# A change to a kernel

A Trainium2 kernel in Tile for eight cores. Each change is traced through the code before it is run; then its result is given, and at the end why.

## The inputs

From the reference program:

~~~python
D_MODEL = 1024
BATCH = 1
SEQ = 1024
DEPTH = 1
GRID_W = 64
N_HEADS_A = 8
HEAD_DIM = 64
W_ATTN = N_HEADS_A * HEAD_DIM
WIN_H = 8
WIN_W = 16
N_BLOCKS_B = 8
BLOCK_W = 64
W_LRU = N_BLOCKS_B * BLOCK_W
CONV_W = 4
C_LRU = 8.0
SPLITS = (W_ATTN, W_ATTN, W_ATTN, W_ATTN, W_LRU, W_LRU, D_MODEL, D_MODEL)
D_IN = sum(SPLITS)
ALPHA = (2 * DEPTH) ** 0.25
BETA = (8 * DEPTH) ** -0.25
LN_EPS = 1e-5
kernel_name = "hybrid_natten_rglru_deepnorm_encoder"
_drawn_inputs = setup_float32
def setup_float32(seed: int = 0) -> dict:
    key = jax.random.key(0)
    ks = jax.random.split(key, 16)
    f32 = jnp.float32
    D = D_MODEL
    x = jax.random.normal(ks[0], (BATCH, SEQ, D), f32)
    emb_ln_g = 1.0 + 0.01 * jax.random.normal(ks[1], (D,), f32)
    emb_ln_b = 0.01 * jax.random.normal(ks[2], (D,), f32)
    w_in = jax.random.normal(ks[3], (DEPTH, D, D_IN), f32) * D ** -0.5
    rpb = 0.1 * jax.random.normal(ks[4], (DEPTH, N_HEADS_A, 2 * WIN_H - 1, 2 * WIN_W - 1), f32)
    conv_w = jax.random.normal(ks[5], (DEPTH, CONV_W, W_LRU), f32) * CONV_W ** -0.5
    conv_b = 0.01 * jax.random.normal(ks[6], (DEPTH, W_LRU), f32)
    lru_gate_w = jax.random.normal(ks[7], (DEPTH, 2, 2, N_BLOCKS_B, BLOCK_W, BLOCK_W), f32) * BLOCK_W ** -0.5
    lru_gate_b = 0.01 * jax.random.normal(ks[8], (DEPTH, 2, 2, N_BLOCKS_B, BLOCK_W), f32)
    a_c = jax.random.uniform(ks[9], (DEPTH, 2, W_LRU), f32, 0.9, 0.999)
    a_base = a_c ** (1.0 / C_LRU)
    lru_lambda = jnp.log(a_base) - jnp.log1p(-a_base)
    w_branch_attn = jax.random.normal(ks[10], (DEPTH, W_ATTN, D), f32) * (W_ATTN ** -0.5) * BETA
    w_branch_lru = jax.random.normal(ks[11], (DEPTH, W_LRU, D), f32) * (W_LRU ** -0.5) * BETA
    b_merge = 0.01 * jax.random.normal(ks[12], (DEPTH, 2, D), f32)
    w_out = jax.random.normal(ks[13], (DEPTH, D, D), f32) * (D ** -0.5) * BETA
    ln_g = 1.0 + 0.01 * jax.random.normal(ks[14], (DEPTH, D), f32)
    ln_b = 0.01 * jax.random.normal(ks[15], (DEPTH, D), f32)
    return {"x": x, "emb_ln_g": emb_ln_g, "emb_ln_b": emb_ln_b, "w_in": w_in, "rpb": rpb,
            "conv_w": conv_w, "conv_b": conv_b, "lru_gate_w": lru_gate_w, "lru_gate_b": lru_gate_b,
            "lru_lambda": lru_lambda, "w_branch_attn": w_branch_attn, "w_branch_lru": w_branch_lru,
            "b_merge": b_merge, "w_out": w_out, "ln_g": ln_g, "ln_b": ln_b}
def setup_float32(seed=0):
    import zlib
    import numpy as np
    out = dict(_drawn_inputs(seed))
    spreads = {}
    factors = {'emb_ln_g': 5.257,
     'emb_ln_b': 4.091,
     'rpb': 8.0,
     'conv_b': 5.943,
     'lru_gate_b': 64.0,
     'w_branch_attn': 3.997,
     'b_merge': 35.963,
     'ln_g': 33.115,
     'ln_b': 32.956}
    for name, (base, spread) in spreads.items():
        noise = np.random.default_rng([zlib.crc32(name.encode()), seed]).standard_normal(out[name].shape)
        drawn = base * np.exp(spread * noise) if base else spread * noise
        out[name] = __import__('jax').numpy.asarray(drawn.astype(out[name].dtype))
    for name, factor in factors.items():
        out[name] = (out[name] * factor).astype(out[name].dtype)
    return out
def setup_inputs():
    return {k: jnp.asarray(v).astype(jnp.bfloat16) for k, v in setup_float32(0).items()}
~~~

## The kernel

This version passes the check below. Lines that stand in the diff are not repeated here, as marked.

~~~python
import contextlib
import math
import ml_dtypes
import numpy as np
import concourse.bass as bass
import concourse.tile as tile
from concourse import mybir
from concourse.replica_groups import get_cc_xor_peer_info
F32 = mybir.dt.float32
BF = mybir.dt.bfloat16
ACT = mybir.ActivationFunctionType
OP = mybir.AluOpType
# ... lines 13 to 19 stand in the diff
    return {
        "rpb": (None, S8, None, None),
        "conv_w": (None, None, S8),
        "conv_b": (None, S8),
        "lru_gate_w": (None, None, None, S8, None, None),
        "lru_gate_b": (None, None, None, S8, None),
        "lru_lambda": (None, None, S8),
    }
def _mask_tables():
    rows, cols = 16, 64
    rs = np.clip(np.arange(rows) - 4, 0, 8)
    cs = np.clip(np.arange(cols) - 8, 0, 48)
    q = np.zeros((64, rows, cols), np.float32)
    k = np.zeros((64, rows, cols), np.float32)
    for a in range(9):
        q[a] = (rs == a)[:, None]
        kr = np.arange(rows)
        k[a] = np.where((kr >= a) & (kr < a + 8), 0.0, BIG)[:, None]
    for a in range(49):
        q[9 + a] = (cs == a)[None, :]
        kc = np.arange(cols)
        k[9 + a] = np.where((kc >= a) & (kc < a + 16), 0.0, BIG)[None, :]
    q = q.reshape(64, 2, 8, 4, 16)[:, :, ::-1, :, ::-1].transpose(0, 1, 3, 2, 4)
    return np.ascontiguousarray(q.reshape(64, 1024)).astype(ml_dtypes.bfloat16), k.reshape(64, 1024).astype(ml_dtypes.bfloat16)
def _route(arm, r, xor):
    p = get_cc_xor_peer_info(arm.logical, xor)
    return r ^ xor, p.peer_pid, p.peer_routing_id, p.peer_dma_mask
def _split_masks(routes):
    far = [i for i, t in enumerate(routes) if t[3] != 0xFFFF]
    near = [i for i, t in enumerate(routes) if t[3] == 0xFFFF]
    used = 0
    masks = [0] * len(routes)
    for i in far + near:
        n = 0
        for e in range(16):
            if n < 2 and (routes[i][3] >> e) & 1 and not (used >> e) & 1:
                masks[i] |= 1 << e
                used |= 1 << e
                n += 1
        assert n == 2
    return masks
def _ap(t, offset, dims):
    return bass.AP(t, offset, dims)
def kernel(tc, ins, outs):
    nc = tc.nc
# ... lines 65 to 265 stand in the diff
        la = T("la", [128, 1024], F32)
        lq = T("lq", [128, 1024], F32)
# ... lines 268 to 292 stand in the diff
            nc.scalar.activation(lm[:, sl], lm[:, sl], ACT.Ln, bias=epsc[:, 2:3])
            nc.scalar.activation(lm[:, sl], lm[:, sl], ACT.Exp, scale=0.5, bias=epsc[:, 3:4])
            if c == 0:
                nc.vector.memset(lm[:, 0:1], 0.5)
            nc.vector.tensor_tensor(ti[:, sl], ti[:, sl], lm[:, sl], OP.mult)
            init = 0.0 if c == 0 else hl[:, 0:1]
            nc.vector.tensor_tensor_scan(hh[:, sl], la[:, sl], ti[:, sl], init, OP.mult, OP.add)
            if c == 0:
                nc.vector.tensor_copy(hl[:], hh[:, 511:512])
        yt = T("yt", [128, 1024])
        def lru_y(hf):
            sl = HS[hf]
            ps = pm.tile([64, 512], F32, name="mm")
# ... lines 306 to 373 stand in the diff
            sm = wk.tile([128, 1], F32, name="sm")
            nc.scalar.activation(p[:], ps[:], ACT.Exp, bias=mx[:], accum_out=sm[:])
# ... lines 376 to 386 stand in the diff
            for g in range(4):
# ... lines 388 to 417 stand in the diff
            for arm in tc.SwitchCoreId([mybir.EngineType.Pool], n=128):
                r = arm.logical % 8
                routes = [_route(arm, r, xr) for xr in range(8)]
                masks = _split_masks(routes)
                cc.remote_dma_fused([
                    bass.RemoteDMATransfer(dma_engine_mask=m, src=yt[:, dst * 128:(dst + 1) * 128],
                                           dst=bass.Dst(yr[:, r, :], rid=rid, pnc=pnc, write_sem=recv.sem))
                    for (dst, pnc, rid, _), m in zip(routes, masks)])
            cc.wait_inc(recv, 16, acquire=[yr[:]])
        mT = T("mT", [128, 8, 128])
        for hb2 in range(2):
            pa = pm.tile([128, 4, 128], F32, name="mm")
            pb = pm.tile([128, 4, 128], F32, name="mm")
            for m in range(4):
                mc = hb2 * 4 + m
                for r in range(8):
                    nc.tensor.matmul(pb[:, m, :], wab[0:64, r, mc * 128:(mc + 1) * 128], yr[0:64, r, :], start=(r == 0), stop=(r == 7))
                    nc.tensor.matmul(pa[:, m, :], wab[64:128, r, mc * 128:(mc + 1) * 128], yr[64:128, r, :], start=(r == 0), stop=(r == 7))
            t1 = wk.tile([128, 4, 128], F32, name="t1")
            t2 = wk.tile([128, 4, 128], F32, name="t2")
            nc.vector.tensor_tensor(t1[:], pa[:], sg[:, hb2 * 4:hb2 * 4 + 4, :], OP.mult)
            nc.vector.tensor_tensor(t2[:], pb[:], sg[:, 8 + hb2 * 4:12 + hb2 * 4, :], OP.mult)
            nc.vector.tensor_tensor(mT[:, hb2 * 4:hb2 * 4 + 4, :], t1[:], t2[:], OP.add)
        fin = T("fin", [128, 1024])
        pos = []
        st2 = T("st2", [128, 2, 6], F32)
        for n in range(2):
            ps = pm.tile([128, 512], F32, name="mm")
            for k in range(4):
                kc = n * 4 + k
                nc.tensor.matmul(ps[:, k * 128:(k + 1) * 128], ho[:, kc, :], ident[:], start=(k == 0), stop=False, skip_group_check=True)
            for k in range(8):
                nc.tensor.matmul(ps[:], mT[:, k, :], wo[:, k, n * 512:(n + 1) * 512], start=False, stop=(k == 7), skip_group_check=True)
            nc.vector.bn_stats(st2[:, n, :], ps[:])
            pos.append(ps)
        mv2 = T("mv2", [128, 2], F32)
        nc.vector.bn_aggr(mv2[:], st2[:].rearrange("p a b -> p (a b)"))
        rs2 = T("rs2", [128, 1], F32)
        nc.scalar.activation(rs2[:], mv2[:, 1:2], ACT.Ln, bias=epsc[:, 1:2])
        nc.scalar.activation(rs2[:], rs2[:], ACT.Exp, scale=-0.5)
        tn = T("tn", [128, 1024], F32)
        for n in range(2):
            nc.vector.scalar_tensor_tensor(tn[:, HS[n]], pos[n][:], mv2[:, 0:1], lngb[:, 0, HS[n]], OP.subtract, OP.mult)
        for n in range(2):
            nc.vector.scalar_tensor_tensor(fin[:, HS[n]], tn[:, HS[n]], rs2[:], lngb[:, 1, HS[n]], OP.mult, OP.add)
        ga = xall
        with tc.collective(replica_groups=GROUPS, shared_outs=[ga[:]], sems=4) as cc:
            for arm in tc.SwitchCoreId([mybir.EngineType.Pool], n=128):
                r = arm.logical % 8
                if r == 0:
                    cc.wait_entry_barrier(synchronizes=[ga[:]])
                    for n in range(2):
                        cc.wait_inc(cc.sems[2 * n], 3 * 16, acquire=[ga[:, 1:4, HS[n]]])
                        cc.wait_inc(cc.sems[2 * n + 1], 4 * 8, acquire=[ga[:, 4:8, HS[n]]])
                else:
                    _, pnc, rid, mask = _route(arm, r, r)
                    for n in range(2):
                        cc.remote_dma(ga[:, r, HS[n]], fin[:, HS[n]], remote_sem=cc.sems[2 * n + (r >= 4)], pid=pnc, routing_id=rid, dma_engine_mask=mask)
        o3 = out[0].rearrange("(r p) f -> p r f", p=128)
        for arm in tc.SwitchCoreId([mybir.EngineType.SP], n=128):
            if arm.logical % 8 == 0:
                nc.sync.dma_start(o3[:, 0, :], fin[:])
                for n in range(2):
                    nc.sync.dma_start(o3[:, 1:4, HS[n]], ga[:, 1:4, HS[n]])
                    nc.sync.dma_start(o3[:, 4:8, HS[n]], ga[:, 4:8, HS[n]])
~~~

## The check

Each version is built for the chip and then run in the instruction-level simulator with its race detector on. The run must end, and the outputs must be finite and agree with the reference within bounds. A version can fail by a data race, a semaphore race, a deadlock, NaN or inf, wrong values, a read of memory that it has not written, or a refusal by the build. The simulator fills memory that was never written with NaN and refuses most reads of bytes that still belong to an earlier tile. Tile gives a tile its slot at its first write; tiles of one tag take their slots in the order in which the code first writes them, while other ready work may be reordered; a deadlock over slots is found when the kernel is built.

## Change 1, to the kernel above

~~~diff
--- before.py
+++ after.py
@@ -13,7 +13,7 @@
 AX = mybir.AxisListType
 ALPHA = 2.0 ** 0.25
 EPS = 1e-5
-BIG = -32768.0
+BIG = -(2.0 ** 20)
 S8 = ("core_a", "core_b", "hbm")
 GROUPS = [list(range(8))]
 def input_shard_spec():
@@ -65,201 +65,209 @@
     out = outs[0]
     x = ins["x"]
     w_in = ins["w_in"]
+    ET = mybir.EngineType
     def hd(a):
         return a.tensor if isinstance(a, bass.AP) else a
     qm_np, km_np = _mask_tables()
-    ident_d = nc.inline_tensor(np.eye(128).astype(ml_dtypes.bfloat16), name="ident_c")
+    bf = ml_dtypes.bfloat16
+    ident_d = nc.inline_tensor(np.eye(128).astype(bf), name="ident_c")
     qm_d = nc.inline_tensor(qm_np, name="qmask_c")
     km_d = nc.inline_tensor(km_np, name="kmask_c")
+    sel = np.zeros((128, 3, 128), np.float32)
+    sel[4:6, 0] = 1.0
+    sel[0:2, 1] = 1.0
+    sel[:, 2, 0:3] = 1.0
+    sel_d = nc.inline_tensor(sel.reshape(128, 384).astype(bf), name="sel_c")
+    hl6 = np.zeros((6, 2), np.float32)
+    hl6[[0, 1], 0] = -1.0
+    hl6[3, 0] = 1.0
+    hl6[2, 1] = -1.0
+    hl6_d = nc.inline_tensor(hl6, name="hl_c")
     pid = nc.partition_id()
     with contextlib.ExitStack() as es:
         cp = es.enter_context(tc.sbuf_pool(name="const", bufs=1))
         wk = es.enter_context(tc.sbuf_pool(name="work", bufs=2))
-        pm = es.enter_context(tc.psum_pool(name="pmm", bufs=4))
+        pm = es.enter_context(tc.psum_pool(name="pmm", bufs=5))
         pt = es.enter_context(tc.psum_pool(name="ptr", bufs=2))
-        pv = es.enter_context(tc.psum_pool(name="ppv", bufs=2))
+        pv = es.enter_context(tc.psum_pool(name="ppv", bufs=1))
         dp = es.enter_context(tc.tile_pool(name="dram", bufs=1, space=bass.MemoryType.DRAM))
+        es.enter_context(tc.manual_schedule(engines={ET.PE, ET.Activation}))
         def T(name, shape, dt=BF):
             return cp.tile(shape, dt, name=name)
-        ident = T("ident", [128, 128])
-        nc.scalar.dma_start(ident[:], ident_d[:, :])
-        vecs = T("vecs", [32, 128])
-        nc.scalar.dma_start(vecs[0:8, :], ins["emb_ln_g"][:].rearrange("(k p) -> k p", p=128))
-        nc.scalar.dma_start(vecs[8:16, :], ins["emb_ln_b"][:].rearrange("(k p) -> k p", p=128))
-        nc.scalar.dma_start(vecs[16:32, :], ins["b_merge"][0].rearrange("t (k p) -> (t k) p", p=128))
         xall = T("xall", [128, 8, 1024])
         wr = T("wr", [128, 6, 8, 64])
         BASES = [2560, 2048, 512, 1024, 0, 1536]
+        ident2 = T("ident2", [128, 128])
+        ident = ident2[:, :]
+        vecs = T("vecs", [32, 128])
+        selt = T("selt", [128, 3, 128])
+        hlm = T("hlm", [6, 2], F32)
         def xload(t0, n):
             nc.sync.dma_start(xall[:, t0:t0 + n, :], x[0, t0 * 128:(t0 + n) * 128, :].rearrange("(i p) f -> p i f", p=128))
         def wslice(j):
             nc.sync.dma_start(wr[:, j, :, :], w_in[0].rearrange("(k p) c -> p k c", p=128)[:, :, bass.ds(pid * 64 + BASES[j], 64)])
+        nc.scalar.dma_start(ident2[:], ident_d[:, :])
         xload(0, 1)
         xload(1, 1)
+        nc.scalar.dma_start(vecs[0:8, :], ins["emb_ln_g"][:].rearrange("(k p) -> k p", p=128))
+        nc.scalar.dma_start(vecs[8:16, :], ins["emb_ln_b"][:].rearrange("(k p) -> k p", p=128))
+        nc.scalar.dma_start(vecs[16:32, :], ins["b_merge"][0].rearrange("t (k p) -> (t k) p", p=128))
         xload(2, 2)
+        nc.scalar.dma_start(selt[:], sel_d[:, :].rearrange("p (a b) -> p a b", a=3))
+        nc.scalar.dma_start(hlm[:], hl6_d[:, :])
         wslice(0)
         wslice(1)
         xload(4, 2)
         xload(6, 2)
         for j in range(2, 6):
             wslice(j)
+        nc.scalar.preload_act_table_set("natural_log_exp_and_others")
+        warm = T("warm", [128, 512])
+        nc.vector.memset(warm[:], 0.0)
         epsc = T("epsc", [128, 4], F32)
         for c, val in enumerate((EPS, EPS / (ALPHA * ALPHA), 1e-30, math.log(0.5))):
             nc.vector.memset(epsc[:, c:c + 1], val)
-        ones = T("ones", [1, 512])
-        nc.gpsimd.memset(ones[:], 1.0)
         u2 = T("u2", [128, 1027])
         nc.gpsimd.memset(u2[:, 0:2], 0.0)
         nc.gpsimd.memset(u2[:, 1024:1027], 0.0)
         gw = T("gw", [128, 2, 128])
         nc.gpsimd.memset(gw[:], 0.0)
-        lam = T("lam", [128, 1])
-        nc.gpsimd.dma_start(lam[:], ins["lru_lambda"][0].rearrange("a c -> (a c)").unsqueeze(1))
+        bz = T("bz", [128, 8, 6])
+        nc.gpsimd.memset(bz[:], 0.0)
         cw = T("cw", [128, 4])
         for d in range(2):
             nc.gpsimd.dma_start(cw[64 * d:64 * d + 64], _ap(hd(ins["conv_w"]), 0, [[1, 64], [64, 4]]), allow_slow_non_contiguous=True)
+        lam = T("lam", [128, 1])
+        nc.gpsimd.dma_start(lam[:], ins["lru_lambda"][0].rearrange("a c -> (a c)").unsqueeze(1))
         cb = T("cb", [128, 1])
         nc.gpsimd.dma_start(cb[:], _ap(hd(ins["conv_b"]), 0, [[0, 2], [1, 64], [1, 1]]), allow_slow_non_contiguous=True)
         gb = T("gb", [128, 2])
-        for d in range(2):
-            nc.gpsimd.dma_start(gb[64 * d:64 * d + 64], _ap(hd(ins["lru_gate_b"]), 128 * d, [[1, 64], [64, 2]]), allow_slow_non_contiguous=True)
-        for d in range(2):
-            nc.gpsimd.dma_start(gw[64 * d:64 * d + 64, :, 64 * d:64 * d + 64],
-                                ins["lru_gate_w"][0, d, :, 0].rearrange("g d e -> d g e"))
         qT = T("qT", [128, 1024])
         kT = T("kT", [128, 1024])
-        ql = T("ql", [128, 1024])
-        kl = T("kl", [128, 1024])
-        vps = pt.tile([128, 32], BF, name="tr")
-        nc.tensor.transpose(vps[:], vecs[:], ident[0:32, 0:32])
+        def warmup(n):
+            ps = pm.tile([128, 512], F32, name="mm")
+            for _ in range(n):
+                nc.tensor.matmul(ps[:], warm[:, 0:128], warm[:], start=True, stop=True)
+        warmup(6)
         vT = T("vT", [128, 32], F32)
-        nc.vector.tensor_copy(vT[:], vps[:])
-        vB = T("vB", [128, 24])
-        nc.vector.tensor_copy(vB[:, 0:16], vps[:, 0:16])
-        nc.vector.tensor_scalar(vB[:, 16:24], vps[:, 0:8], 0.125, None, OP.mult)
+        vB = T("vB", [128, 16])
         hb = T("hb", [128, 16], F32)
-        nc.vector.tensor_scalar(hb[:], vps[:, 16:32], 0.5, None, OP.mult)
+        def vec_prep():
+            vps = pt.tile([128, 32], BF, name="tr")
+            nc.tensor.transpose(vps[:], vecs[:], ident[0:32, 0:32])
+            nc.vector.tensor_copy(vB[:], vps[:, 0:16])
+            nc.vector.tensor_copy(bz[:, :, 3], vps[:, 8:16])
+            nc.vector.tensor_copy(vT[:], vps[:])
+            nc.vector.tensor_scalar(hb[:], vps[:, 16:32], 0.5, None, OP.mult)
         wf = T("wf", [128, 3, 8, 128])
-        wbr = T("wbr", [1, 3, 128])
+        wrow = T("wrow", [6, 3, 128])
+        shi = T("shi", [6, 3, 128])
+        slo = T("slo", [6, 128], F32)
         def fold_w(c):
             for h in range(2):
                 j = 2 * c + h
-                gcol = vB[:, 16:24] if j == 4 else vB[:, 0:8]
-                nc.gpsimd.tensor_tensor(wf[:, c, :, 64 * h:64 * h + 64], wr[:, j, :, :], gcol.unsqueeze(2).broadcast_to([128, 8, 64]), OP.mult)
-        def bias_row(c):
-            ps = pm.tile([1, 128], F32, name="mm")
+                nc.gpsimd.tensor_tensor(wf[:, c, :, 64 * h:64 * h + 64], wr[:, j, :, :], vB[:, 0:8].unsqueeze(2).broadcast_to([128, 8, 64]), OP.mult)
+        def sums(c):
+            ps = pm.tile([6, 128], F32, name="mm")
             for h in range(2):
                 for k in range(8):
-                    nc.tensor.matmul(ps[:, 64 * h:64 * h + 64], vB[:, 8 + k:9 + k], wr[:, 2 * c + h, k, :], start=(k == 0), stop=(k == 7))
-            if c == 2:
-                nc.vector.tensor_scalar(wbr[:, c, 0:64], ps[:, 0:64], 0.125, None, OP.mult)
-                nc.vector.tensor_copy(wbr[:, c, 64:128], ps[:, 64:128])
-            else:
-                nc.vector.tensor_copy(wbr[:, c, :], ps[:])
+                    nc.tensor.matmul(ps[:, 64 * h:64 * h + 64], bz[:, k, :], wr[:, 2 * c + h, k, :], start=(k == 0), stop=False)
+                for k in range(8):
+                    nc.tensor.matmul(ps[:, 64 * h:64 * h + 64], selt[:, 2, 0:6], wf[:, c, k, 64 * h:64 * h + 64], start=False, stop=(k == 7))
+            nc.vector.tensor_copy(shi[:, c, :], ps[:])
+            nc.vector.tensor_tensor(slo[:], ps[:], shi[:, c, :], OP.subtract)
+            nc.vector.tensor_scalar(slo[:], slo[:], hlm[:, 1:2], None, OP.mult)
+            nc.vector.scalar_tensor_tensor(wrow[:, c, :], shi[:, c, :], hlm[:, 0:1], slo[:], OP.mult, OP.add)
         xT = T("xT", [128, 8, 1024])
         mvs = T("mvs", [128, 8, 2], F32)
         rstd = T("rstd", [128, 8], F32)
+        cols = T("cols", [128, 8, 6])
+        rows6 = T("rows6", [6, 1024])
+        rsb = T("rsb", [128, 1024], F32)
         def stats(t):
             st = wk.tile([128, 2, 6], F32, name="st")
             for c in range(2):
                 nc.vector.bn_stats(st[:, c, :], xall[:, t, c * 512:(c + 1) * 512])
             nc.vector.bn_aggr(mvs[:, t, :], st[:].rearrange("p a b -> p (a b)"))
-        def rst(t0, n):
-            nc.scalar.activation(rstd[:, t0:t0 + n], mvs[:, t0:t0 + n, 1], ACT.Ln, bias=epsc[:, 0:1])
-            nc.scalar.activation(rstd[:, t0:t0 + n], rstd[:, t0:t0 + n], ACT.Exp, scale=-0.5)
-        def norm(t):
-            nc.vector.tensor_scalar(xall[:, t, :], xall[:, t, :], mvs[:, t, 0:1], rstd[:, t:t + 1], OP.subtract, OP.mult)
-        def trans(t):
+        def trans(t, eng):
             tr = pt.tile([128, 8, 128], BF, name="tr")
             for k in range(8):
-                nc.tensor.transpose(tr[:, k, :], xall[:, t, k * 128:(k + 1) * 128], ident[:])
-            nc.scalar.activation(xT[:, :, t * 128:(t + 1) * 128], tr[:], ACT.Copy)
+                nc.tensor.transpose(tr[:, k, :], xall[:, t, k * 128:(k + 1) * 128], ident)
+            dst = xT[:, :, t * 128:(t + 1) * 128]
+            if eng == "act":
+                nc.scalar.activation(dst, tr[:], ACT.Copy)
+            else:
+                nc.vector.tensor_copy(dst, tr[:])
+        HS = [slice(0, 512), slice(512, 1024)]
+        def row_vecs(hf):
+            ts = slice(4 * hf, 4 * hf + 4)
+            lv = wk.tile([128, 4], F32, name="lv")
+            nc.scalar.activation(lv[:], mvs[:, ts, 1], ACT.Ln, bias=epsc[:, 0:1])
+            nc.scalar.activation(rstd[:, ts], lv[:], ACT.Exp, scale=-0.5)
+            nc.scalar.activation(cols[:, ts, 3], lv[:], ACT.Exp, scale=0.5)
+            nc.vector.tensor_copy(cols[:, ts, 0:3:2], mvs[:, ts, 0:1].broadcast_to([128, 4, 2]))
+            nc.vector.tensor_tensor(cols[:, ts, 1], mvs[:, ts, 0], cols[:, ts, 0], OP.subtract)
+            nc.vector.tensor_copy(cols[:, ts, 4], rstd[:, ts])
+            nc.vector.tensor_tensor(cols[:, ts, 5], rstd[:, ts], cols[:, ts, 4], OP.subtract)
+            ps = pt.tile([6, 4, 128], BF, name="tr")
+            for i in range(4):
+                nc.tensor.transpose(ps[:, i, :], cols[:, 4 * hf + i, :], ident)
+            nc.vector.tensor_copy(rows6[:, HS[hf]], ps[:].rearrange("p a b -> p (a b)"))
+            pb = pm.tile([128, 512], F32, name="mm")
+            nc.tensor.matmul(pb[:], selt[0:6, 0, :], rows6[:, HS[hf]], start=True, stop=True)
+            nc.scalar.activation(rsb[:, HS[hf]], pb[:], ACT.Copy)
         def proj(hf, c):
             ps = pm.tile([128, 512], F32, name="mm")
             for k in range(8):
-                nc.tensor.matmul(ps[:], wf[:, c, k, :], xT[:, k, hf * 512:(hf + 1) * 512], start=(k == 0), stop=False)
-            nc.tensor.matmul(ps[:], wbr[:, c, :], ones[:], start=False, stop=True)
+                nc.tensor.matmul(ps[:], wf[:, c, k, :], xT[:, k, HS[hf]], start=(k == 0), stop=False)
             return ps
+        def proj_end(ps, hf, c):
+            nc.tensor.matmul(ps[:], wrow[:, c, :], rows6[:, HS[hf]], start=False, stop=True)
         zb = T("zb", [64, 1024])
         szb = T("szb", [64, 1024])
         za = T("za", [128, 1024])
         sza = T("sza", [128, 1024])
         vTt = T("vTt", [128, 4, 16, 32])
-        def ev_u(hf):
-            sl = slice(hf * 512, (hf + 1) * 512)
-            ps = proj(hf, 0)
-            nc.scalar.activation(u2[0:64, 2 + hf * 512:2 + hf * 512 + 512], ps[64:128, :], ACT.Copy)
-            nc.vector.tensor_copy(u2[64:128, 1 + 512 * (1 - hf):1 + 512 * (1 - hf) + 512], ps[64:128, ::-1])
-            nc.scalar.activation(zb[:, sl], ps[0:64, :], ACT.Copy)
-        def ev_kv(hf):
-            sl = slice(hf * 512, (hf + 1) * 512)
-            ps = proj(hf, 1)
-            nc.scalar.activation(kT[0:64, sl], ps[0:64, :], ACT.Copy)
-            nc.vector.tensor_tensor(kl[0:64, sl], ps[0:64, :], kT[0:64, sl], OP.subtract)
-            for i, (g0, gs, c0, cstep) in enumerate(((0, 3, 0, 32), (1, 1, 8, 16))):
-                src = _ap(ps.tensor, ps[64:128, c0:c0 + 1].offset, [list(ps[64:128, 0:1].ap[0]), [cstep, 2], [64, 8], [1, 32]])
+        def ev_u(ps, hf):
+            sl = HS[hf]
+            nc.vector.tensor_tensor(u2[0:64, 2 + hf * 512:2 + hf * 512 + 512], ps[64:128, :], rsb[64:128, sl], OP.mult)
+            nc.scalar.activation(u2[64:128, 1 + 512 * (1 - hf):1 + 512 * (1 - hf) + 512], u2[0:64, 2 + hf * 512:2 + hf * 512 + 512][:, ::-1], ACT.Copy)
+            nc.vector.tensor_tensor(zb[:, sl], ps[0:64, :], rsb[0:64, sl], OP.mult)
+        def ev_kv(ps, hf):
+            sl = HS[hf]
+            nc.vector.scalar_tensor_tensor(kT[0:64, sl], ps[0:64, :], 0.125, rsb[0:64, sl], OP.mult, OP.mult)
+            pp = list(ps[64:128, 0:1].ap[0])
+            rp = list(rsb[64:128, 0:1].ap[0])
+            for g0, gs, c0, cstep in ((0, 3, 0, 32), (1, 1, 8, 16)):
+                src = _ap(ps.tensor, ps[64:128, c0:c0 + 1].offset, [pp, [cstep, 2], [64, 8], [1, 32]])
+                rsv = _ap(rsb.tensor, rsb[64:128, hf * 512 + c0:hf * 512 + c0 + 1].offset, [rp, [cstep, 2], [64, 8], [1, 32]])
                 dst = (vTt[64:128, 0:4:3, :, :] if gs == 3 else vTt[64:128, 1:3, :, :])[:, :, 8 * hf:8 * hf + 8, :]
-                if i == 0:
-                    nc.scalar.activation(dst, src, ACT.Copy)
-                else:
-                    nc.vector.tensor_copy(dst, src)
-        def ev_qz(hf):
-            sl = slice(hf * 512, (hf + 1) * 512)
-            ps = proj(hf, 2)
+                nc.vector.tensor_tensor(dst, src, rsv, OP.mult)
+        def ev_qz(ps, hf):
+            sl = HS[hf]
             src = ps[0:64, :].rearrange("p (r g c) -> p r g c", g=4, c=16)[:, ::-1, :, ::-1]
+            rsv = rsb[0:64, sl].rearrange("p (r g c) -> p r g c", g=4, c=16)[:, ::-1, :, ::-1]
             dst = qT[0:64, sl].rearrange("p (g r c) -> p r g c", g=4, c=16)
-            nc.scalar.activation(dst, src, ACT.Copy)
-            nc.vector.tensor_tensor(ql[0:64, sl].rearrange("p (g r c) -> p r g c", g=4, c=16), src, dst, OP.subtract)
-            nc.scalar.activation(za[64:128, sl], ps[64:128, :], ACT.Tanh, scale=0.5)
-            nc.vector.scalar_tensor_tensor(sza[64:128, sl], za[64:128, sl], 1.0, ps[64:128, :], OP.add, OP.mult)
-        stats(0)
-        stats(1)
-        rst(0, 2)
-        fold_w(0)
-        bias_row(0)
-        stats(2)
-        stats(3)
-        for t in (0, 1):
-            norm(t)
-            trans(t)
-        rst(2, 2)
-        stats(4)
-        stats(5)
-        for t in (2, 3):
-            norm(t)
-            trans(t)
-        rst(4, 2)
-        ev_u(0)
-        fold_w(1)
-        bias_row(1)
-        fold_w(2)
-        bias_row(2)
-        stats(6)
-        stats(7)
-        for t in (4, 5):
-            norm(t)
-            trans(t)
-        rst(6, 2)
-        for t in (6, 7):
-            norm(t)
-            trans(t)
-        ev_u(1)
+            nc.vector.tensor_tensor(dst, src, rsv, OP.mult)
+            nc.vector.tensor_tensor(za[64:128, sl], ps[64:128, :], rsb[64:128, sl], OP.mult)
         lsm = T("lsm", [128, 6], F32)
-        nc.scalar.activation(lsm[:, 0:1], lam[:], ACT.Abs)
-        nc.scalar.activation(lsm[:, 1:2], lsm[:, 0:1], ACT.Exp, scale=-1.0)
-        nc.scalar.activation(lsm[:, 2:3], lsm[:, 1:2], ACT.Ln, bias=1.0)
-        nc.vector.tensor_scalar(lsm[:, 3:4], lam[:], -1.0, 0.0, OP.mult, OP.max)
-        nc.vector.tensor_tensor(lsm[:, 3:4], lsm[:, 3:4], lsm[:, 2:3], OP.add)
-        nc.vector.tensor_scalar(lsm[:, 4:5], lsm[:, 3:4], -4.0, None, OP.mult)
-        nc.vector.tensor_scalar(lsm[:, 5:6], lsm[:, 3:4], 4.0, None, OP.mult)
         gbh = T("gbh", [128, 2], F32)
-        nc.vector.tensor_scalar(gbh[:], gb[:], 0.5, None, OP.mult)
         cbf = T("cbf", [128, 1], F32)
-        nc.vector.tensor_copy(cbf[:], cb[:])
         dg = T("dg", [128, 4, 128])
-        idb = ident[:].unsqueeze(1).broadcast_to([128, 4, 128])
-        nc.vector.tensor_tensor(dg[0:64], idb[0:64], cw[0:64, :].unsqueeze(2).broadcast_to([64, 4, 128]), OP.mult)
-        nc.vector.tensor_tensor(dg[64:128], idb[64:128], cw[64:128, ::-1].unsqueeze(2).broadcast_to([64, 4, 128]), OP.mult)
+        def lru_consts_act():
+            nc.scalar.activation(lsm[:, 0:1], lam[:], ACT.Abs)
+            nc.scalar.activation(lsm[:, 1:2], lsm[:, 0:1], ACT.Exp, scale=-1.0)
+            nc.scalar.activation(lsm[:, 2:3], lsm[:, 1:2], ACT.Ln, bias=1.0)
+        def lru_consts():
+            nc.vector.tensor_scalar(lsm[:, 3:4], lam[:], -1.0, 0.0, OP.mult, OP.max)
+            nc.vector.tensor_tensor(lsm[:, 3:4], lsm[:, 3:4], lsm[:, 2:3], OP.add)
+            nc.vector.tensor_scalar(lsm[:, 4:5], lsm[:, 3:4], -4.0, None, OP.mult)
+            nc.vector.tensor_scalar(lsm[:, 5:6], lsm[:, 3:4], 4.0, None, OP.mult)
+            nc.vector.tensor_scalar(gbh[:], gb[:], 0.5, None, OP.mult)
+            nc.vector.tensor_copy(cbf[:], cb[:])
+            idb = ident.unsqueeze(1).broadcast_to([128, 4, 128])
+            nc.gpsimd.tensor_tensor(dg[0:64], idb[0:64], cw[0:64, :].unsqueeze(2).broadcast_to([64, 4, 128]), OP.mult)
+            nc.gpsimd.tensor_tensor(dg[64:128], idb[64:128], cw[64:128, ::-1].unsqueeze(2).broadcast_to([64, 4, 128]), OP.mult)
         uc = T("uc", [128, 1024])
         tr_ = T("th_r", [128, 1024], F32)
         ti = T("th_i", [128, 1024], F32)
@@ -268,25 +276,21 @@
         lm = T("lm", [128, 1024], F32)
         hh = T("hh", [128, 1024])
         hl = T("hl", [128, 1], F32)
-        HS = [slice(0, 512), slice(512, 1024)]
-        def lru_a(c):
-            sl = HS[c]
+        def lru_conv(c):
             ps = pm.tile([128, 512], F32, name="mm")
             for j in range(4):
                 nc.tensor.matmul(ps[:], dg[:, j, :], u2[:, c * 512 + j:c * 512 + j + 512], start=(j == 0), stop=(j == 3))
-            nc.vector.tensor_scalar(uc[:, sl], ps[:], cbf[:], None, OP.add)
-            psr = pm.tile([128, 512], F32, name="mm")
-            nc.tensor.matmul(psr[:], gw[:, 0, :], uc[:, sl], start=True, stop=True)
-            nc.scalar.activation(tr_[:, sl], psr[:], ACT.Tanh, scale=0.5, bias=gbh[:, 0:1])
-            psi = pm.tile([128, 512], F32, name="mm")
-            nc.tensor.matmul(psi[:], gw[:, 1, :], uc[:, sl], start=True, stop=True)
-            nc.scalar.activation(ti[:, sl], psi[:], ACT.Tanh, scale=0.5, bias=gbh[:, 1:2])
+            nc.vector.tensor_scalar(uc[:, HS[c]], ps[:], cbf[:], None, OP.add)
+        def lru_gate(c, g, dst):
+            ps = pm.tile([128, 512], F32, name="mm")
+            nc.tensor.matmul(ps[:], gw[:, g, :], uc[:, HS[c]], start=True, stop=True)
+            nc.scalar.activation(dst[:, HS[c]], ps[:], ACT.Tanh, scale=0.5, bias=gbh[:, g:g + 1])
         def lru_b(c):
             sl = HS[c]
             nc.scalar.activation(la[:, sl], tr_[:, sl], ACT.Exp, scale=lsm[:, 4:5], bias=lsm[:, 4:5])
             nc.scalar.activation(lq[:, sl], tr_[:, sl], ACT.Tanh, scale=lsm[:, 5:6], bias=lsm[:, 5:6])
+            nc.scalar.activation(lm[:, sl], la[:, sl], ACT.Square)
             nc.vector.scalar_tensor_tensor(ti[:, sl], ti[:, sl], 1.0, uc[:, sl], OP.add, OP.mult)
-            nc.scalar.activation(lm[:, sl], la[:, sl], ACT.Square)
             nc.vector.scalar_tensor_tensor(lm[:, sl], lm[:, sl], 1.0, lq[:, sl], OP.add, OP.mult)
         def lru_c(c):
             sl = HS[c]
@@ -306,68 +310,64 @@
             nc.tensor.matmul(ps[:], ident[:, 0:64], hh[:, sl], start=True, stop=False)
             nc.tensor.matmul(ps[:], ident[:, 64:128], hh[:, HS[1 - hf]][:, ::-1], start=False, stop=True)
             nc.vector.scalar_tensor_tensor(yt[0:64, sl], ps[:], 0.5, szb[:, sl], OP.mult, OP.mult)
-        lru_a(0)
-        ev_kv(0)
-        lru_a(1)
-        ev_kv(1)
-        lru_b(0)
-        lru_b(1)
-        nc.scalar.activation(szb[:], zb[:], ACT.Tanh, scale=0.5)
-        ev_qz(0)
-        ev_qz(1)
-        nc.vector.scalar_tensor_tensor(szb[:], szb[:], 1.0, zb[:], OP.add, OP.mult)
-        nc.gpsimd.dma_start(qT[64:128, :], qm_d[:, :])
-        nc.gpsimd.dma_start(kT[64:128, :], km_d[:, :])
-        nc.gpsimd.memset(ql[64:128, :], 0.0)
-        nc.gpsimd.memset(kl[64:128, :], 0.0)
+        K0 = [0, 8, 24, 32]
+        KIND = [0, 1, 1, 2]
         PAD = 160
         rpad = dp.tile([1, PAD * 2 + 465], BF, name="rpad")
-        rph = ins["rpb"][0, 0].rearrange("a b -> (a b)").unsqueeze(0)
-        rt = rpad[:, :]
-        nc.sync.dma_start(rpad[:, PAD:PAD + 465], rph)
-        nc.sync.dma_start(_ap(rt.tensor, rt.offset, [[PAD + 465, 2], [1, PAD]]), _ap(rph.tensor, rph.offset, [[0, 2], [1, PAD]]))
         bias = T("bias", [128, 6, 384])
         ub = dp.tile([3, 16, 23 * 32], BF, name="ub")
-        ut = ub[:, :, :]
-        for s in range(3):
-            nc.sync.dma_start(ub[s].rearrange("p (r j) -> p r j", j=32),
-                              _ap(rt.tensor, rt.offset + PAD - 4 * 31 - 8 * s, [[1, 16], [31, 23], [1, 32]]))
-        for R in range(2):
+        def late_small_loads():
+            q = nc.gpsimd
+            for d in range(2):
+                q.dma_start(gb[64 * d:64 * d + 64], _ap(hd(ins["lru_gate_b"]), 128 * d, [[1, 64], [64, 2]]), allow_slow_non_contiguous=True)
+            for d in range(2):
+                q.dma_start(gw[64 * d:64 * d + 64, :, 64 * d:64 * d + 64],
+                            ins["lru_gate_w"][0, d, :, 0].rearrange("g d e -> d g e"))
+        def bias_loads():
+            q = nc.gpsimd
+            q.dma_start(qT[64:128, :], qm_d[:, :])
+            q.dma_start(kT[64:128, :], km_d[:, :])
+            rph = ins["rpb"][0, 0].rearrange("a b -> (a b)").unsqueeze(0)
+            rt = rpad[:, :]
+            ut = ub[:, :, :]
+            q.dma_start(rpad[:, PAD:PAD + 465], rph)
+            q.dma_start(_ap(rt.tensor, rt.offset, [[PAD + 465, 2], [1, PAD]]), _ap(rph.tensor, rph.offset, [[0, 2], [1, PAD]]))
             for s in range(3):
-                nc.sync.dma_start(bias[:, R * 3 + s, :],
-                                  _ap(ut.tensor, ut.offset + s * 16 * 736 + (4 - 4 * R) * 32, [[32, 8], [736, 16], [1, 384]]))
+                q.dma_start(ub[s].rearrange("p (r j) -> p r j", j=32),
+                            _ap(rt.tensor, rt.offset + PAD - 4 * 31 - 8 * s, [[1, 16], [31, 23], [1, 32]]))
+            for R in range(2):
+                for s in range(3):
+                    q.dma_start(bias[:, R * 3 + s, :],
+                                _ap(ut.tensor, ut.offset + s * 16 * 736 + (4 - 4 * R) * 32, [[32, 8], [736, 16], [1, 384]]))
         wg = T("wg", [128, 8, 2048])
-        for c in range(4):
-            nc.sync.dma_start(wg[:, :, c * 512:(c + 1) * 512],
-                              w_in[0].rearrange("(k p) c -> p k c", p=128)[:, :, 3072 + c * 512:3072 + (c + 1) * 512])
         wab = T("wab", [128, 8, 1024])
-        nc.sync.dma_start(wab[0:64, :, :], ins["w_branch_lru"][0].rearrange("(r p) n -> p r n", p=64))
-        nc.sync.dma_start(wab[64:128, :, :], ins["w_branch_attn"][0].rearrange("(r p) n -> p r n", p=64))
         wo = T("wo", [128, 8, 1024])
-        nc.sync.dma_start(wo[:], ins["w_out"][0].rearrange("(k p) n -> p k n", p=128))
         lngb = T("lngb", [128, 2, 1024])
-        nc.sync.dma_start(lngb[:, 0, :], ins["ln_g"][0:1, :].partition_broadcast(128) if hasattr(ins["ln_g"][0:1, :], "partition_broadcast") else _ap(hd(ins["ln_g"]), 0, [[0, 128], [1, 1024]]))
-        nc.sync.dma_start(lngb[:, 1, :], ins["ln_b"][0:1, :].partition_broadcast(128) if hasattr(ins["ln_b"][0:1, :], "partition_broadcast") else _ap(hd(ins["ln_b"]), 0, [[0, 128], [1, 1024]]))
-        K0 = [0, 8, 24, 32]
-        KIND = [0, 1, 1, 2]
+        def bulk_loads():
+            q = nc.sync
+            for c in range(4):
+                q.dma_start(wg[:, :, c * 512:(c + 1) * 512],
+                            w_in[0].rearrange("(k p) c -> p k c", p=128)[:, :, 3072 + c * 512:3072 + (c + 1) * 512])
+            q.dma_start(wab[0:64, :, :], ins["w_branch_lru"][0].rearrange("(r p) n -> p r n", p=64))
+            q.dma_start(wab[64:128, :, :], ins["w_branch_attn"][0].rearrange("(r p) n -> p r n", p=64))
+            q.dma_start(wo[:], ins["w_out"][0].rearrange("(k p) n -> p k n", p=128))
+            q.dma_start(lngb[:, 0, :], _ap(hd(ins["ln_g"]), 0, [[0, 128], [1, 1024]]))
+            q.dma_start(lngb[:, 1, :], _ap(hd(ins["ln_b"]), 0, [[0, 128], [1, 1024]]))
         va = T("va", [128, 4, 4, 64])
-        vps2 = pt.tile([128, 4, 4, 64], BF, name="tr")
-        for rc in range(4):
-            for g in range(4):
-                nc.tensor.transpose(vps2[:, rc, g, :], vTt[64:128, g, 4 * rc:4 * rc + 4, :].rearrange("p r c -> p (r c)"), ident[64:128, 64:128])
-        nc.vector.tensor_copy(va[:], vps2[:])
         k3 = kT[:, :].rearrange("p (r c) -> p r c", c=64)
-        kl3 = kl[:, :].rearrange("p (r c) -> p r c", c=64)
         z3 = sza[:, :].rearrange("p (r c) -> p r c", c=64)
         y3 = yt[:, :].rearrange("p (r c) -> p r c", c=64)
-        def att(R, g, po):
+        def v_tr():
+            vps2 = pt.tile([128, 4, 4, 64], BF, name="tr")
+            for rc in range(4):
+                for g in range(4):
+                    nc.tensor.transpose(vps2[:, rc, g, :], vTt[64:128, g, 4 * rc:4 * rc + 4, :].rearrange("p r c -> p (r c)"), ident[64:128, 64:128])
+            nc.vector.tensor_copy(va[:], vps2[:])
+        def att_s(R, g):
             ps = pm.tile([128, 384], F32, name="mm")
             qs = slice(R * 512 + g * 128, R * 512 + g * 128 + 128)
-            rw = (slice(4 * R, 4 * R + 12), slice(K0[g], K0[g] + 32))
-            nc.tensor.matmul(ps[:], qT[:, qs], k3[:, rw[0], rw[1]], start=True, stop=False)
-            nc.tensor.matmul(ps[:], qT[:, qs], kl3[:, rw[0], rw[1]], start=False, stop=False)
-            nc.tensor.matmul(ps[:], ql[:, qs], k3[:, rw[0], rw[1]], start=False, stop=False)
-            nc.tensor.matmul(ps[:], ident[:], bias[:, R * 3 + KIND[g], :], start=False, stop=True)
+            nc.tensor.matmul(ps[:], qT[:, qs], k3[:, 4 * R:4 * R + 12, K0[g]:K0[g] + 32], start=True, stop=False)
+            nc.tensor.matmul(ps[:], ident, bias[:, R * 3 + KIND[g], :], start=False, stop=True)
             mx = wk.tile([128, 1], F32, name="mx")
             nc.vector.tensor_reduce(mx[:], ps[:], AX.X, OP.max, negate=True)
             p = wk.tile([128, 384], BF, name="p")
@@ -376,11 +376,15 @@
             rv = wk.tile([128, 1], F32, name="rv")
             nc.vector.reciprocal(rv[:], sm[:])
             nc.vector.tensor_scalar(p[:], p[:], rv[:], None, OP.mult)
+            return p
+        def att_t(R, g, p):
             tp = pt.tile([128, 3, 128], BF, name="tr")
             for c in range(3):
-                nc.tensor.transpose(tp[:, c, :], p[:, c * 128:(c + 1) * 128], ident[:])
+                nc.tensor.transpose(tp[:, c, :], p[:, c * 128:(c + 1) * 128], ident)
             pT = wk.tile([128, 3, 128], BF, name="pT")
-            nc.any.tensor_copy(pT[:], tp[:])
+            nc.vector.tensor_copy(pT[:], tp[:])
+            return pT
+        def att_v(R, g, pT, po):
             for c in range(3):
                 nc.tensor.matmul(po[64:128, g, :], va[:, R + c, g, :], pT[:, c, :], start=(c == 0), stop=(c == 2), tile_position=(0, 64))
         def att_out(R, po):
@@ -388,30 +392,124 @@
                 nc.vector.scalar_tensor_tensor(y3[64:128, 8 * R:8 * R + 8, 16 * g:16 * g + 16],
                                                po[64:128, g, ::-1].rearrange("p (r c) -> p r c", c=16), 0.5,
                                                z3[64:128, 8 * R:8 * R + 8, 16 * g:16 * g + 16], OP.mult, OP.mult)
+        ho = T("ho", [128, 8, 128])
+        hof = T("hof", [128, 8, 128], F32)
+        mub = T("mub", [128, 128], F32)
+        rso = T("rso", [128, 128], F32)
+        sg = T("sg", [128, 16, 128])
+        def own_rows():
+            po_ = pm.tile([128, 2, 128], F32, name="mm")
+            own = rows6[:, bass.ds(pid * 128, 128)]
+            nc.tensor.matmul(po_[:, 0, :], selt[0:6, 1, :], own, start=True, stop=True)
+            nc.tensor.matmul(po_[:, 1, :], selt[0:6, 0, :], own, start=True, stop=True)
+            nc.scalar.activation(mub[:], po_[:, 0, :], ACT.Copy)
+            nc.scalar.activation(rso[:], po_[:, 1, :], ACT.Copy)
+            bc = [128, 8, 128]
+            nc.gpsimd.tensor_tensor(hof[:], xT[:, :, bass.ds(pid * 128, 128)], mub[:].unsqueeze(1).broadcast_to(bc), OP.subtract)
+            nc.gpsimd.tensor_tensor(hof[:], hof[:], rso[:].unsqueeze(1).broadcast_to(bc), OP.mult)
+            for k in range(8):
+                nc.vector.tensor_scalar(ho[:, k, :], hof[:, k, :], vT[:, k:k + 1], vT[:, 8 + k:9 + k], OP.mult, OP.add)
+        gps = {}
+        def gate_mm(mc):
+            if mc % 4 == 0:
+                gps[mc // 4] = pm.tile([128, 4, 128], F32, name="mm")
+            ps = gps[mc // 4]
+            for k in range(8):
+                nc.tensor.matmul(ps[:, mc % 4, :], wg[:, k, mc * 128:(mc + 1) * 128], ho[:, k, :], start=(k == 0), stop=(k == 7))
+        def gate_act(b4):
+            for m in range(4):
+                mc = b4 * 4 + m
+                nc.scalar.activation(sg[:, mc, :], gps[b4][:, m, :], ACT.Tanh, scale=0.5, bias=hb[:, mc:mc + 1])
+            hs = 0.5 / ALPHA
+            nc.vector.tensor_scalar(sg[:, b4 * 4:b4 * 4 + 4, :], sg[:, b4 * 4:b4 * 4 + 4, :], hs, hs, OP.mult, OP.add)
+        trans(0, "act")
+        vec_prep()
+        stats(0)
+        fold_w(0)
+        trans(1, "act")
+        stats(1)
+        trans(2, "act")
+        stats(2)
+        lru_consts_act()
+        trans(3, "act")
+        stats(3)
+        sums(0)
+        row_vecs(0)
+        pz0 = proj(0, 0)
+        proj_end(pz0, 0, 0)
+        trans(4, "act")
+        stats(4)
+        ev_u(pz0, 0)
+        late_small_loads()
+        lru_consts()
+        trans(5, "act")
+        stats(5)
+        fold_w(1)
+        trans(6, "act")
+        stats(6)
+        trans(7, "act")
+        stats(7)
+        pz1 = proj(1, 0)
+        sums(1)
+        row_vecs(1)
+        proj_end(pz1, 1, 0)
+        ev_u(pz1, 1)
+        fold_w(2)
+        bulk_loads()
+        bias_loads()
+        pk0 = proj(0, 1)
+        proj_end(pk0, 0, 1)
+        lru_conv(0)
+        lru_conv(1)
+        ev_kv(pk0, 0)
+        lru_gate(0, 0, tr_)
+        lru_gate(0, 1, ti)
+        lru_gate(1, 0, tr_)
+        lru_gate(1, 1, ti)
+        lru_b(0)
+        pk1 = proj(1, 1)
+        proj_end(pk1, 1, 1)
+        ev_kv(pk1, 1)
+        lru_b(1)
+        sums(2)
+        nc.scalar.activation(szb[:], zb[:], ACT.Tanh, scale=0.5)
+        pq0 = proj(0, 2)
+        proj_end(pq0, 0, 2)
+        ev_qz(pq0, 0)
+        pq1 = proj(1, 2)
+        proj_end(pq1, 1, 2)
+        ev_qz(pq1, 1)
+        v_tr()
+        nc.scalar.activation(sza[64:128, :], za[64:128, :], ACT.Tanh, scale=0.5)
+        own_rows()
+        nc.scalar.preload_act_table_set("natural_log_exp_and_others")
         lru_c(0)
         lru_c(1)
-        lru_y(0)
-        lru_y(1)
-        for R in range(2):
-            po = pv.tile([128, 4, 128], F32, name="pv")
-            for g in range(4):
-                att(R, g, po)
-            att_out(R, po)
-        ho = T("ho", [128, 8, 128])
-        for k in range(8):
-            nc.vector.tensor_scalar(ho[:, k, :], xT[:, k, bass.ds(pid * 128, 128)], vT[:, k:k + 1], vT[:, 8 + k:9 + k], OP.mult, OP.add)
-        sg = T("sg", [128, 16, 128])
-        for b4 in range(4):
-            ps = pm.tile([128, 4, 128], F32, name="mm")
-            for m in range(4):
-                mc = b4 * 4 + m
-                for k in range(8):
-                    nc.tensor.matmul(ps[:, m, :], wg[:, k, mc * 128:(mc + 1) * 128], ho[:, k, :], start=(k == 0), stop=(k == 7))
-            for m in range(4):
-                mc = b4 * 4 + m
-                nc.scalar.activation(sg[:, mc, :], ps[:, m, :], ACT.Tanh, scale=0.5, bias=hb[:, mc:mc + 1])
-            hs = 0.5 / ALPHA
-            nc.vector.tensor_scalar(sg[:, b4 * 4:b4 * 4 + 4, :], sg[:, b4 * 4:b4 * 4 + 4, :], hs, hs, OP.mult, OP.add)
+        nc.vector.scalar_tensor_tensor(szb[:], szb[:], 1.0, zb[:], OP.add, OP.mult)
+        nc.vector.scalar_tensor_tensor(sza[64:128, :], sza[64:128, :], 1.0, za[64:128, :], OP.add, OP.mult)
+        tiles = [(R, g) for R in range(2) for g in range(4)]
+        ps_, pts = {}, {}
+        ps_[0] = att_s(*tiles[0])
+        ps_[1] = att_s(*tiles[1])
+        nc.scalar.preload_act_table_set("exp_and_others")
+        pos_ = [pv.tile([128, 4, 128], F32, name="pv"), None]
+        for i in range(8):
+            gate_mm(2 * i)
+            pts[i] = att_t(*tiles[i], ps_[i])
+            if i == 0:
+                lru_y(0)
+                lru_y(1)
+            gate_mm(2 * i + 1)
+            if i + 2 < 8:
+                ps_[i + 2] = att_s(*tiles[i + 2])
+            att_v(*tiles[i], pts[i], pos_[tiles[i][0]])
+            if i % 2 == 1:
+                gate_act(i // 2)
+            if i == 3:
+                att_out(0, pos_[0])
+                pos_[1] = pv.tile([128, 4, 128], F32, name="pv")
+        att_out(1, pos_[1])
+        nc.scalar.preload_act_table_set("natural_log_exp_and_others")
         yr = T("yr", [128, 8, 128])
         with tc.collective(replica_groups=GROUPS, shared_outs=[yr[:]], sems=1) as cc:
             (recv,) = cc.sems
~~~

### Trace

1. Hunks in order.
 - `BIG` becomes -2^20.
 - Constants `sel_d` and `hl6_d` are new; `pm` goes 4→5 and `pv` 2→1; `manual_schedule` covers PE and Activation.
 - Load order moves; `ones`, `ql`, `kl`, `wbr`, `norm` and `rst` go; `warm`, `bz`, `selt`, `hlm`, `wrow`, `shi`, `slo`, `cols`, `rows6`, `rsb` and `lv` come.
 - LayerNorm is folded past the projection: `xT` holds raw x, and `proj_end` plus `rsb` correct it.
 - `ev_u`, `ev_kv` and `ev_qz` scale by `rsb`; 0.125 moves from q to k.
 - The `lru_a` work is split; bias loads go to the gpsimd queue; attention is split into `att_s`, `att_t` and `att_v`; gates interleave with it; `own_rows` adds `hof`, `mub` and `rso`; table preloads are added.

2. `BIG`. -2^20 is a power of two, exact in bf16. An allowed key meets 0.0 from both tables, so its score carries no large term. A masked one gets -2^20 or -2^21, whose `Exp` after the row maximum is 0. Each row keeps its 8×16 window. Closed.

3. PSUM banks: 5 + 2 + 1 = 8, the bank count in the Trainium skill's PSUM page. The largest tiles, `[128, 8, 128]` BF and `[128, 4, 128]` F32, are 2048 bytes. Fits.

4. SBUF, bytes per partition, rounded to 32.
 - `ident2` to `hlm`: 256+16384+6144+256+768+32 = 23840.
 - `warm`, `epsc`, `u2`, `gw`, `bz` and four small columns: 1024+32+2080+512+96+128 → 27712.
 - `qT`, `kT`, `vT`, `vB`, `hb`, `wf`: 4096+224+6144 → 38176.
 - `wrow`, `shi`, `slo`, `xT`: 2048+16384 → 56608.
 - `mvs`, `rstd`, `cols`, `rows6`, `rsb`: 192+2048+4096 → 62944.
 - `zb`..`sza`, `vTt`, `lsm`/`gbh`/`cbf`, `dg`, `uc`: 8192+4096+96+1024+2048 → 78400.
 - Five F32 LRU tiles, `hh`, `hl`, `yt`, `bias`: 20480+2048+32+2048+4608 → 107616.
 - `wg`, `wab`, `wo`, `lngb`, `va`: 32768+32768+4096+2048 → 179296.
 - `ho`, `hof`, `mub`, `rso`, `sg`: 11264 → 190560.
 - `yr`, `mT`, `fin`, three small, `tn`: 6144+128+4096 → 200928.
 - `work`, two slots each: 2×(64+4·32+768+768+2048+2048) = 11648 → 212576.
 The Trainium skill's SBUF page gives 224 KiB less 16 KiB, about 208 KiB. It fits with a few hundred bytes left. Builder constants of a few words would fit too; the margin stays a risk.

5. Algebra of `sums`. Rows 0..2 get `selt[:, 2, 0:3]`=1, the column sum S of `wf`; row 3 gets beta·w through `bz[:, :, 3]`; rows 4 and 5 are zero. `wrow` = `shi`*`hlm[:,0]` + `slo`: rows are -Shi, -Shi, -Slo, +B, 0, 0. `rows6` rows are mean_hi, mean_lo, mean_hi, std, rstd_hi, rstd_lo. The product is -Shi·mean - Slo·mean_hi + B·std, and times rstd gives the normalised projection plus B. Does `hlm` index match? `hl6[[0, 1], 0]`, `hl6[3, 0]` and `hl6[2, 1]` do. `rsb` uses `sel[4:6, 0]` (rstd) and `mub` uses `sel[0:2, 1]` (mean). Consistent.

6. Accumulation flags in `sums`. For h=0, k=0 starts and the second loop's k=7 stops; h=1's start clears the bank's bits, not its data, and h=0 is already complete. In `gate_mm`, four groups share a bank but each runs k=0..7 before the next starts. `pz1` stays open over `sums(1)` and `row_vecs(1)`, but those have their own `mm` tiles and thus other banks. Closed.

7. First writers. `bz`: gpsimd memset, then column 3 in `vec_prep`, before `sums(0)`. `vB`: `vec_prep` precedes `fold_w(0)`. `rows6`/`rsb` halves: `row_vecs(0)` precedes `proj_end(pz0, 0, 0)`, `row_vecs(1)` precedes `proj_end(pz1, 1, 0)`. `cols` columns 0 and 2 from the `0:3:2` copy, column 3 from the `Exp` before it, then 1, 4, 5: all six. `wrow[:, 2]`: `sums(2)` precedes `proj_end(pq0, 0, 2)`; `fold_w(2)` is earlier. `gb` and `gw` loads precede `lru_consts` and `lru_gate`. `hof`, `mub` and `rso` are written before use. Does the dropped `ql[64:128]` zeroing leave a reader? The matmuls using `ql` and `kl` went too.

8. `u2`. For hf=0 the lower half gets columns 2..513 and the upper half 513..1024, reversed from the lower; for hf=1, 514..1025 and 1..512. Memset columns 0, 1 and 1024..1026 supply what remains, and overlaps are program-ordered tiles under Tile. `lru_conv(1)` reads 512..1026. Covered.

9. Operand legality. `tensor_tensor(u2[0:64], ps[64:128, :], rsb[64:128, sl])` has one PSUM and one SBUF input, the limit the PSUM page sets. `ev_kv` and `ev_qz` also have one each. New two-SBUF operations (`sza` with `za`, `cols` arithmetic, `shi` with `slo`) start both inputs in one quadrant, so the Vector page's hang condition is not met. Gpsimd's `hof` and `dg` operations touch SBUF only. In `ev_kv`, `rsv` uses the same steps as `src`; c0=0, cstep 32 gives groups 0 and 3, c0=8, cstep 16 gives 1 and 2, matching `K0`. `ev_qz` reverses both inputs alike. `own_rows` slices `rows6` by `pid` on PE and `xT` on gpsimd; the passing code slices by `pid` on sync and vector. The Trainium skill does not say whether that register exists on every engine, a small open risk.

10. Can fixed PE and ACT order deadlock over slots? The `mm` sequence of the attention and gate part is s0, s1, gps0, y0, y1, s2, s3, gps1, s4, s5, gps2, s6, s7, gps3. Even if the five slots went in a strict ring, gps1 (index 7) would wait for gps0 (index 2). gps0 is released by `gate_act(0)` at i=1, traced before `gate_mm(4)` at i=2, and its input `gate_mm(3)` is earlier still. gps2 would wait on s2, s4 on y0; both have readers traced earlier. gps3 (13) would wait on s4 (8). No cycle.
 `pv`: `pos_[1]` is first written by `att_v` at i=4, after `att_out(0, pos_[0])` at i=3. `p`: with two slots, p2 is first written by `att_s(2)` after `att_t(0)` has read p0; i=5 repeats it, i=7 allocates none. `tr`: each is read by an earlier-traced copy. On ACT, `lv` waits only on Vector stats and `rsb` on PE work already issued. Closed.

11. Startup order. PE runs warmup, T0, `vps`, T1..T3, `sums(0)`, `row_vecs(0)`, `proj(0, 0)`. `sums(0)` waits on gpsimd `fold_w(0)`, which waits on `vB`, copied from `vps` already issued. ACT's `lru_consts_act` waits only for the `lam` DMA. No back edge.

12. Moved DMAs. `rpad` → `ub` → `bias` are now gpsimd DMAs with unchanged patterns. The DMA page warns that one queue does not order dependent DMAs; these go through Tile DRAM tiles, which track the dependence and add semaphore waits. Closed on that.

13. Precision. Dropping `ql` and `kl` rounds q and k once to bf16. Scores have spread about 5.257²·8/8 ≈ 28, so relative rounding near 0.0017 on each side gives about 0.06 in a logit. Against that, raw x is exact where normalised `xall` was rounded before, an error of the same order. The z gate is rounded to bf16 like `zb`. Probably inside the bounds, not proven.

14. The tail's `ident[:]`, `lngb`, `wab`, `wo` and `epsc` keep their names; `ga = xall` is remotely written inside the collective that has it in `shared_outs`, and the local readers of `xall` before that are the traced transposes and stats. Closed.

15. Weighing. No certain fault was found. The riskiest new access is the correction matmul over `wrow` and `rows6`, closed by `hl6[[0, 1], 0] = -1.0` with the `cols` layout. Residual risks, by order met: the thin SBUF margin, the `pid` slice on PE, and the lost low halves of q and k. The forecast is a pass.

Verdict before the run: it passes the check (chance of passing: 75 in 100).

### Result

The version passed the check.

## Why change 1 passed

A near version read memory that it had not written, or went out of bounds:

~~~text
concourse.bass_interp.WorkerFailure: Worker process crashed during simulation: 1 (exit code 1), 2 (exit code 1), 3 (exit code 1), 4 (exit code 1), 5 (exit code 1), 6 (exit code 1), 7 (exit code 1), 8 (exit code 1)
Worker 1 raised RuntimeError: Attempt to read data for sbuf tensor gb_165 (id: 20) accessed memory that's uninitialized
(The other workers' errors are in this exception's `raised`, and on stderr.)
~~~

From that version to this one:

~~~diff
--- before.py
+++ after.py
@@ -71,5 +71,5 @@
     qm_np, km_np = _mask_tables()
     bf = ml_dtypes.bfloat16
-    ident_d = nc.inline_tensor(np.concatenate([np.eye(128), 8.0 * np.eye(128)], 1).astype(bf), name="ident_c")
+    ident_d = nc.inline_tensor(np.eye(128).astype(bf), name="ident_c")
     qm_d = nc.inline_tensor(qm_np, name="qmask_c")
     km_d = nc.inline_tensor(km_np, name="kmask_c")
@@ -98,7 +98,6 @@
         wr = T("wr", [128, 6, 8, 64])
         BASES = [2560, 2048, 512, 1024, 0, 1536]
-        ident2 = T("ident2", [128, 256])
-        ident = ident2[:, 0:128]
-        ident8 = ident2[:, 128:256]
+        ident2 = T("ident2", [128, 128])
+        ident = ident2[:, :]
         vecs = T("vecs", [32, 128])
         selt = T("selt", [128, 3, 128])
@@ -442,6 +441,6 @@
         stats(4)
         ev_u(pz0, 0)
+        late_small_loads()
         lru_consts()
-        late_small_loads()
         trans(5, "act")
         stats(5)
~~~

The nearest break is the order of one load and one read. Tile traces dependences in the order the code writes them, so a read placed above its only writer gets no wait on it. Here `late_small_loads()` stands before `lru_consts()`. Its `q.dma_start(gb[64 * d:64 * d + 64], ...)` fills both 64-partition halves before `nc.vector.tensor_scalar(gbh[:], gb[:], 0.5, None, OP.mult)` reads them.

The near version has these two calls swapped. Its message names `gb_165` as uninitialized, and `lru_consts` holds the only read of `gb` in the printed lines, so the pair is settled by the code although the message does not name the reader. The `gw` loads sit in the same function, but `gw` had its memset and its reader `lru_gate` comes later, so only `gb` shows.

The other edit to `ident2`, 256 columns to 128, changes no access to `gb`; `ident8` has no reader in the printed new version. The deciding rule comes from the message and the stated check: never-written memory is NaN and a read of it like this one fails. In the earlier passing kernel the `gb` loads stood far above the `gbh` multiply.

The trace in hindsight. The forecast was right. Step 7 decided it: "`gb` and `gw` loads precede `lru_consts` and `lru_gate`" is exactly the order that the near version breaks.

Step 4's sum recounts to 212576 bytes, leaving a few hundred of about 212,800; the build accepts it. The slot sequence in step 10 recounts too: in a strict ring index 7 would wait on index 2, and 13 on 8.

Step 4's margin over builder constants, step 9's `pid` slice on PE and step 13's "Probably inside the bounds" were guesses. The result settles all three for the build and the simulator only; a chip run is not run.

To carry over. When small loads are moved into helper functions called late, check for each destination without a memset that the load call is traced before the first helper that reads it, as `gb` before `gbh`.
